# A change to a kernel

A Trainium2 kernel in raw Bass. Each change is traced through the code before it is run; then its result is given, and at the end why.

## The inputs

From the reference program:

~~~python
D_MODEL = 1024
BATCH = 1
SEQ = 256
DEPTH = 1
GRID_W = 64
HEAD_DIM = 64
NA_HEADS = 8
NA_KH_MAX = 8
NA_KW = 16
NA_WIDTH = NA_HEADS * HEAD_DIM
SWA_Q_HEADS = 8
SWA_KV_HEADS = 2
SWA_WINDOW = 128
SWA_BLOCK = 128
SWA_Q_WIDTH = SWA_Q_HEADS * HEAD_DIM
SWA_KV_WIDTH = SWA_KV_HEADS * HEAD_DIM
ROPE_THETA = 500000.0
ROPE_DIM = HEAD_DIM // 4
D_FF = 4 * D_MODEL
IN_WIDTH = 3 * NA_WIDTH + SWA_Q_WIDTH + 2 * SWA_KV_WIDTH + 2 * D_MODEL
IN_SPLITS = [
    NA_WIDTH,
    2 * NA_WIDTH,
    3 * NA_WIDTH,
    3 * NA_WIDTH + SWA_Q_WIDTH,
    3 * NA_WIDTH + SWA_Q_WIDTH + SWA_KV_WIDTH,
    3 * NA_WIDTH + SWA_Q_WIDTH + 2 * SWA_KV_WIDTH,
    3 * NA_WIDTH + SWA_Q_WIDTH + 2 * SWA_KV_WIDTH + D_MODEL,
]
DEEPNORM_ALPHA = (2.0 * DEPTH) ** 0.25
DEEPNORM_BETA = (8.0 * DEPTH) ** -0.25
LN_EPS = 1e-5
MASK_VALUE = -1e30
DEPTH_2 = 2
N_A = DEPTH_2 // 2
N_B = DEPTH_2 - N_A
POOL_WINDOWS = (2, 4, 8, 16)
N_POOL_GROUPS = len(POOL_WINDOWS)
N_KV_HEADS = 4
WINDOW = 128
def setup_inputs(seed=0):
    out = dict(first_inputs(seed))
    for name, value in second_inputs(seed + 1).items():
        if name != "x":
            out[name + "_2"] = value
    return out
def setup_inputs(seed=0):
    import zlib
    import numpy as np
    out = dict(_drawn_inputs(seed))
    spreads = {}
    factors = {'b_in': 6.442,
     'na_rpb': 8.0,
     'swa_sink': 8.0,
     'w_branch_swa': 2.695,
     'b_ff1': 3.956,
     'sinks_2': 3.289,
     'ffn_conv_b_2': 3.724}
    for name, (base, spread) in spreads.items():
        noise = np.random.default_rng([zlib.crc32(name.encode()), seed]).standard_normal(out[name].shape)
        drawn = base * np.exp(spread * noise) if base else spread * noise
        out[name] = __import__('jax').numpy.asarray(drawn.astype(out[name].dtype))
    for name, factor in factors.items():
        out[name] = (out[name] * factor).astype(out[name].dtype)
    return out
~~~

## The kernel

This version passes the check below. Parts that the changes do not touch are left out, as marked.

~~~python
from contextlib import ExitStack
import numpy as np
import concourse.bass as bass
from concourse import mybir
F32 = mybir.dt.float32
F32R = mybir.dt.float32r
I32 = mybir.dt.int32
ALU = mybir.AluOpType
ACT = mybir.ActivationFunctionType
AX_X = mybir.AxisListType.X
P = 128
T = 256
TT = T // P
D = 1024
DC = D // P
HD = 64
# ... lines 17 to 24 left out
ALPHA = float(2.0 ** 0.25)
LN_EPS = 1e-5
RMS_EPS = 1e-6
# ... lines 28 to 34 stand in the diff
U_QKV = 0
U_GATE = U_QKV + 9
U_BRANCH = U_GATE + 8
U_WOUT = U_BRANCH + 4
U_FF = U_WOUT + 4
PAIRS1 = F1 // (2 * P)
U_POOL = U_FF + 2 * PAIRS1
U_GLU0 = U_POOL + 1
PAIRS2 = F2 // (2 * P)
U_KV = U_GLU0 + 3 * PAIRS2
# ... lines 45 to 51 left out
    for base in (U_GLU0, U_GLU1):
# ... lines 53 to 56 left out
UP_INDEX = {n: q for q, n in enumerate(output_tile_units())}
OUT_MOST = 3
LN1, LN2, MIXPRE0, MIXPOST0, FFNPRE0, FFNPOST0, MIXPRE1, MIXPOST1, FFNPRE1, FFNPOST1 = range(10)
S_LN0 = 10
X_LN0, X_O1, X_MIXED, X_LN1, X_POOL, X_FFN0, X_KV, X_Q, X_O2, X_FFN1 = range(10)
# ... lines 62 to 68 left out
    ("conv0", 16 * PAIRS2), ("conv1", 16 * PAIRS2), ("sink1", HEADS_SWA), ("sink2", HEADS_2),
# ... lines 70 to 76 stand in the diff
    for name, w in widths:
# ... lines 78 to 87 left out
        self.eng, self.sem, self.n, self.offset = eng, sem, 0, 0
    def link(self, ins):
        ins.then_inc(self.sem, 1)
        self.n += 1
        self.eng.wait_ge(self.sem, self.n + self.offset)
# ... lines 93 to 98 left out
    def unit(self, n):
        return n
# ... lines 101 to 106 left out
class Looped:
    def __init__(self, i, ups, pairs):
        self.i, self.ups, self.pairs = i, ups, pairs
    def unit(self, n):
        return n + 6 * self.i
    def landed(self, n):
        return 16 * (n // RING + 1) + 32 * self.i
    def up(self, q):
        return q + self.ups * self.i
    def pair(self, j):
# ... lines 117 to 123 stand in the diff
            return ctx.enter_context(nc.sbuf_tensor(name, shape, dt))
        def sem(name):
            return ctx.enter_context(nc.semaphore(name))
        w32 = [sb(f"w32_{s}", [P, UNIT]) for s in range(RING)]
        w_hi = [sb(f"w_hi{s}", [P, UNIT], F32R) for s in range(RING)]
        w_lo = [sb(f"w_lo{s}", [P, UNIT], F32R) for s in range(RING)]
        x_hi = [sb(f"x_hi{s}", [P, DC, T], F32R) for s in range(2)]
        x_lo = [sb(f"x_lo{s}", [P, DC, T], F32R) for s in range(2)]
# ... lines 132 to 135 left out
        ident = sb("ident", [P, P])
# ... lines 137 to 143 left out
        res = sb("res", [P, DC, T])
        proj = sb("proj", [P, 18, T])
        raw = proj[:, 0:DC, :]
        sq = proj[:, DC:2 * DC, :]
        rows = [sb(f"rows{s}", [P, 2 * T]) for s in range(2)]
        stat = sb("stat", [P, 11, 8])
# ... lines 150 to 161 left out
        glu_u = [region[:, k * 2 * (T + 2):(k + 1) * 2 * (T + 2)].rearrange("p (t n) -> p t n", t=2)
                 for k in range(2)]
        glu_c = [region[:, 1056 + k * 2 * T:1056 + (k + 1) * 2 * T].rearrange("p (t n) -> p t n", t=2)
                 for k in range(2)]
        glu_g = region[:, 2080:2080 + 2 * T].rearrange("p (t n) -> p t n", t=2)
# ... lines 167 to 177 stand in the diff
        angle = [scores[0][:, 0:T], scores[0][:, T:2 * T], scores[1][:, 0:T], scores[1][:, T:2 * T]]
        v_tok2 = v_tok[:, :, 0:4 * HD]
# ... lines 180 to 185 stand in the diff
        pos_landed = sem("pos_landed")
# ... lines 187 to 189 left out
        w_lo_ready = sem("w_lo_ready")
        unit_done = sem("unit_done")
        up_read = sem("up_read")
        x_hi_ready = sem("x_hi_ready")
        x_ready = sem("x_ready")
# ... lines 195 to 210 left out
        sq_ready = sem("sq_ready")
        sum_ready = sem("sum_ready")
        mean_ready = sem("mean_ready")
# ... lines 214 to 226 stand in the diff
        rot_ready = sem("rot_ready")
# ... lines 228 to 238 left out
        mixed_ready = sem("mixed_ready")
# ... lines 240 to 245 left out
# ... lines 246 to 252 stand in the diff
        out_stored = sem("out_stored")
        block = ctx.enter_context(nc.Block())
        def pcol(name, c, n=1):
            return par[:, PAR[name] + c:PAR[name] + c + n]
        def pdyn(name, c, n=1):
            return par[:, bass.ds(PAR[name] + c, n)]
        def ccol(name, c=0, n=1):
            return con[:, CON[name] + c:CON[name] + c + n]
        def shifted(handle, width, offset):
            return bass.AP(handle[:, :].tensor, offset + P, [[width, P], [-P, 2], [1, T]])
        def pair_view(ap):
# ... lines 264 to 276 stand in the diff
# ... lines 277 to 282 left out
        def add_squares(engine, e, chain, k, step):
            ins = add_group(engine, e, chain, sq[:, 0:2, :], sq, step, lambda gr: e.wait_ge(sq_ready, 4 * k + gr + 1))
            if ins is not None:
                ins.then_inc(sum_ready, 1)
# ... lines 287 to 318 left out
        def _(pool):
# ... lines 320 to 336 left out
            def residual_plus_bias(bias, fill):
                for c in range(DC):
                    pool.wait_ge(x_ready, DC * fill + c + 1)
                    ins = g.tensor_scalar(res[:, c, :], res[:, c, :], ALPHA, pcol(bias, c), ALU.mult, ALU.add)
                    if c % 2:
                        ins.then_inc(res_b_ready, 1)
# ... lines 343 to 355 stand in the diff
            def add_values(k, wait_group):
                for step in range(1, 4):
                    ins = add_group(g, pool, chain, mean_total(k), raw, step, wait_group)
                ins.then_inc(mean_ready, 1)
            def square_sum(k):
                for step in range(1, 4):
                    add_squares(g, pool, chain, k, step)
# ... lines 363 to 371 left out
            for h in range(16):
# ... lines 373 to 386 stand in the diff
# ... lines 387 to 393 left out
                with pool.Fori(0, (PAIRS2 - 1) // 2) as i:
                    at = Looped(i, 4, 2)
                    product(at, rounds + 1, rounds)
# ... lines 397 to 414 stand in the diff
# ... lines 415 to 421 left out
            def square(k, gr, src, ready=None, value=0):
                if ready is not None:
                    act.wait_ge(ready, value)
                if k:
                    act.wait_ge(stat_done, k)
                a.activation(sq[:, 2 * gr:2 * gr + 2, :], src, ACT.Square).then_inc(sq_ready, 1)
# ... lines 428 to 507 left out
            def squares_of_units(k, units):
                for gr in range(4):
                    if units == U_WO and gr < 3:
                        next_split(STRAIGHT, units + gr)
# ... lines 512 to 526 stand in the diff
                act.wait_ge(unit_done, at.unit(n + 1))
# ... lines 528 to 543 left out
            with act.Fori(0, (PAIRS1 - 4) // 3) as i:
                at = Looped(i, 3, 3)
# ... lines 546 to 560 stand in the diff
                for gr in range(4):
                    wait_added(act, index, gr)
                    name, which = fills[0]
                    for c in (2 * gr, 2 * gr + 1):
                        a.activation(x_hi[which % 2][:, c, :], res[:, c, :], ACT.Copy, scale=pcol(name, c))\
                            .then_inc(x_hi_ready, 1)
                    square(k, gr, res[:, 2 * gr:2 * gr + 2, :])
                for name, which in fills[1:]:
                    for c in range(DC):
                        a.activation(x_hi[which % 2][:, c, :], res[:, c, :], ACT.Copy, scale=pcol(name, c))\
                            .then_inc(x_hi_ready, 1)
# ... lines 572 to 595 left out
            def glu(base, layer):
# ... lines 597 to 600 left out
                with act.Fori(0, GLU_ROUNDS) as i:
                    at = Looped(i, 4, 2)
                    glu_pair(at, base, layer, 3)
# ... lines 604 to 614 stand in the diff
            next_split(STRAIGHT, U_KV)
# ... lines 616 to 628 left out
# ... lines 629 to 635 stand in the diff
                act.wait_ge(out_turned, 2 * t + 1)
                a.activation(out_tok[:, t, 0:2 * T], down[2 * t][:, :], ACT.Copy).then_inc(out_act_ready, 1)
        @block.tensor
        def _(pe):
# ... lines 640 to 644 left out
            def tile(at, n, t, fill, chunks_from=None):
# ... lines 646 to 650 left out
                for c in range(DC):
                    if chunks_from is not None and t == 0:
                        pe.wait_ge(x_ready, chunks_from + c + 1)
                    ins = product(up[s][:, t * T:(t + 1) * T], c * UC + t * P, s, x_hi[fill % 2][:, c, :],
# ... lines 655 to 660 stand in the diff
            def sum_unit(at, n, j, slots, first, last):
                s = n % RING
                pe.wait_ge(w_lo_ready, at.unit(n + 1))
# ... lines 664 to 670 left out
# ... lines 671 to 677 stand in the diff
                            skip_group_check=True)
                if with_mean:
                    pe.wait_ge(mean_ready, k + 1)
                    for t in range(TT):
# ... lines 682 to 697 stand in the diff
                for t in range(TT):
                    ins = nc.tensor.transpose(down[c // 2][:, (c % 2) * T + t * P:(c % 2) * T + (t + 1) * P],
                                              xn_tok[:, t, c * P:(c + 1) * P], ident[:, :])
# ... lines 701 to 707 stand in the diff
                for kc in range(TT):
                    col = (tl % 2) * T + kc * P
# ... lines 710 to 784 left out
            for q in range(4):
# ... lines 786 to 790 left out
                for o in range(4):
                    b = 2 * branch + o // 2
                    if q >= 2 and o % 2 == 0:
                        pe.wait_ge(mixed_ready, o // 2 + 1)
                    for c in range(4):
                        ins = product(down[b][:, (o % 2) * T:(o % 2 + 1) * T], c * 512 + o * P, s,
                                      x_hi[X_O1 % 2][:, 4 * branch + c, :], x_lo[X_O1 % 2][:, 4 * branch + c, :],
# ... lines 798 to 807 stand in the diff
                sum_unit(at, U_FF + 2 * j, j - 1, 3, j == 1, False)
# ... lines 809 to 815 left out
# ... lines 816 to 823 stand in the diff
                pe.wait_ge(x_ready, DC * X_POOL + 2 * gr + 2)
# ... lines 825 to 831 left out
            ins.then_inc(unit_done, 1)
            statistics(MIXPOST0, False)
# ... lines 834 to 840 stand in the diff
                spread(k_pre, False)
# ... lines 842 to 853 left out
                sum_unit(STRAIGHT, base + 3 * PAIRS2 - 1, PAIRS2 - 1, 2, False, True)
# ... lines 855 to 861 stand in the diff
            spread(MIXPRE1, False)
            def partners(n, first_tile):
                pe.wait_ge(up_read, UP_INDEX[n] + 1)
                for t in range(2):
                    ins = m(up[n % RING][:, t * T:(t + 1) * T], ccol("perm2", 0, P), proj[:, first_tile + t, :],
                            start=(t == 0), stop=True, skip_group_check=True)
# ... lines 868 to 936 left out
            for t in range(TT):
                for q in range(2):
# ... lines 939 to 945 stand in the diff
        @block.vector
        def _(dve):
# ... lines 948 to 987 left out
            chain.link(v.tensor_scalar(angle[0], angle[0], ccol("inv_freq2"), None, ALU.mult))
# ... lines 989 to 1002 left out
            chain.link(v.tensor_scalar(sin2[:, :], sin2[:, :], ccol("sign2"), None, ALU.mult))
# ... lines 1004 to 1051 left out
            def denominators(h, with_sink):
                dve.wait_ge(p_ready, h + 1)
                src = small[:, 1, 2 * h:2 * h + 2]
                if with_sink:
                    chain.link(v.tensor_tensor(small[:, 3, 2 * h:2 * h + 2], src, small[:, 2, 2 * h:2 * h + 2], ALU.add))
                    src = small[:, 3, 2 * h:2 * h + 2]
                v.reciprocal(small[:, 4, 2 * h:2 * h + 2], src).then_inc(rden_ready, 1)
            def attention_out(fill, chunk):
                dve.wait_ge(x_hi_ready, hi_count[fill] + chunk + 1)
# ... lines 1061 to 1070 stand in the diff
                    dve.wait_ge(bias_ready, 1)
# ... lines 1072 to 1090 left out
            for half in range(2):
# ... lines 1092 to 1102 left out
                for q in range(2):
                    gr = 2 * half + q
                    dve.wait_ge(x_hi_ready, hi_count[X_MIXED] + gr + 1)
                    v.scalar_tensor_tensor(out=x_lo[X_MIXED % 2][:, 2 * gr:2 * gr + 2, :],
                                           in0=raw[:, 2 * gr:2 * gr + 2, :], scalar=0.5,
# ... lines 1108 to 1138 stand in the diff
            def post_scale(k, g_name, index):
                for c in range(DC):
                    ins = v.scalar_tensor_tensor(out=raw[:, c, :], in0=raw[:, c, :], scalar=pcol(g_name, c),
# ... lines 1142 to 1150 stand in the diff
                        dve.wait_ge(x_hi_ready, hi_count[which] + c + 1)
                        v.scalar_tensor_tensor(out=x_lo[which % 2][:, c, :], in0=res[:, c, :], scalar=pcol(name, c),
                                               in1=x_hi[which % 2][:, c, :].bitcast(F32), op0=ALU.mult,
                                               op1=ALU.subtract).then_inc(x_ready, 1)
            for gr in range(4):
# ... lines 1156 to 1158 left out
                v.tensor_tensor(raw[:, 2 * gr:2 * gr + 2, :], pair_view(up[n % RING][:, :]),
                                res[:, 2 * gr:2 * gr + 2, :], ALU.add).then_inc(up_read, 1)
                if gr < 3:
                    next_split(STRAIGHT, n)
# ... lines 1163 to 1178 stand in the diff
                s = j % 3
# ... lines 1180 to 1206 left out
            dve.wait_ge(res_b_ready, 8)
# ... lines 1208 to 1246 stand in the diff
                    ins = v.tensor_scalar(raw[:, c, :], down[gr][:, (c % 2) * T:(c % 2 + 1) * T],
# ... lines 1248 to 1255 stand in the diff
                first = PAIRS2 * layer
# ... lines 1257 to 1283 left out
                if j == PAIRS2 - 1:
                    next_split(at, units[1])
# ... lines 1286 to 1292 stand in the diff
# ... lines 1293 to 1297 left out
                for j in range(3 + 2 * GLU_ROUNDS, PAIRS2):
# ... lines 1299 to 1311 stand in the diff
                                twice(rows[MIXPRE1 % 2][:, 0:T]), ALU.mult).then_inc(up_read, 1)
                dve.wait_ge(up_read, UP_INDEX[n] + 1)
# ... lines 1314 to 1343 left out
            for gr in range(4):
                n = U_WO + gr
                dve.wait_ge(unit_done, n + 1)
                v.tensor_copy(raw[:, 2 * gr:2 * gr + 2, :], pair_view(up[n % RING][:, :])).then_inc(up_read, 1)
                if gr < 3:
                    next_split(STRAIGHT, n)
# ... lines 1350 to 1361 stand in the diff
# ... lines 1362 to 1382 left out
    for half in range(2):
# ... lines 1384 to 1402 left out
        rows = np.concatenate([i["ffn_conv_w_2"][layer], i["ffn_conv_b_2"][layer][None]])
# ... lines 1404 to 1416 left out
    return np.ascontiguousarray(np.concatenate([blocks[name] for name, _ in PARAM_WIDTHS], axis=1))
def shape_constants():
# ... lines 1419 to 1425 left out
    half = HD // 8
# ... lines 1427 to 1429 left out
    partner1 = np.where(d < half, p + half, np.where(d < 2 * half, p - half, p))[:, 0]
# ... lines 1431 to 1448 stand in the diff
    out[:, :, GRID_W - KW:GRID_W - KW + rpb.shape[2]] = rpb[:, first:first + 2 * GRID_ROWS - 1]
    return np.stack([out[:, :, GRID_W - 1 - c:2 * GRID_W - 1 - c].reshape(HEADS_NA, -1) for c in range(GRID_W)])
def kernel(**inputs):
# ... lines 1452 to 1454 left out
    arrays = {
        "x_in": np.ascontiguousarray(i["x"][0]),
# ... lines 1457 to 1462 stand in the diff
# ... lines 1463 to 1468 left out
~~~

## The check

Each version is built for the chip and then run in the instruction-level simulator with its race detector on. The run must end, and the outputs must be finite and agree with the reference within bounds. A version can fail by a data race, a semaphore race, a deadlock, NaN or inf, wrong values, a read of memory that it has not written, or a refusal by the build. The simulator fills memory that was never written with NaN and refuses most reads of bytes that still belong to an earlier tile.

## Change 1, to the kernel above

~~~diff
--- before.py
+++ after.py
@@ -28,7 +28,8 @@
 MASKED = -1e30
 SCALE = float(HD) ** -0.5
 POOL_WINDOWS = (2, 4, 8, 16)
-PAD = POOL_WINDOWS[-1]
+BAND0 = P + POOL_WINDOWS[-1]
+BAND_W = BAND0 + P
 UNIT = 2048
 UC = UNIT // DC
 RING = 3
@@ -70,7 +71,7 @@
 ]
 CONST_WIDTHS = [
     ("na_mask", GRID_W), ("swa_mask", P + T), ("mask2", P + T), ("cos1", T), ("sin1", T),
-    ("perm1", P), ("perm2", P), ("pool_fix", 4 * PAD), ("inv_freq2", 1), ("sign2", 1),
+    ("perm1", P), ("perm2", P), ("inv_freq2", 1), ("sign2", 1),
 ]
 def offsets(widths):
     at, out = 0, {}
@@ -117,7 +118,7 @@
         return j + self.pairs * self.i
 STRAIGHT = Straight()
 GLU_ROUNDS = (PAIRS2 - 5) // 2
-def build(nc, x, w_stream, params, consts, rpb, positions, out):
+def build(nc, x, w_stream, params, consts, bands, rpb, positions, out):
     ctx = ExitStack()
     with ctx:
         def sb(name, shape, dt=F32):
@@ -167,11 +168,10 @@
         glu_m = region[:, 2592:2592 + 2 * T].rearrange("p (t n) -> p t n", t=2)
         relu_v = glu_m
         gflat = gates[:, :, :].rearrange("p c n -> p (c n)")
-        pooled = gflat[:, 0:DC * (T + PAD)].rearrange("p (c n) -> p c n", c=DC)
-        run_a = gflat[:, DC * (T + PAD):DC * (T + PAD) + 2 * (T + PAD)].rearrange("p (c n) -> p c n", c=2)
-        run_b = gflat[:, DC * (T + PAD) + 2 * (T + PAD):DC * (T + PAD) + 4 * (T + PAD)].rearrange("p (c n) -> p c n", c=2)
+        band = gflat[:, 0:len(POOL_WINDOWS) * BAND_W]
         x_tok = gates[:, 0:8, :].rearrange("p (t c) n -> p t (c n)", t=TT)
         xn_tok = gates[:, 8:16, :].rearrange("p (t c) n -> p t (c n)", t=TT)
+        h_tok = xn_tok
         out_tok = x_tok
         pos_i = probs[0][:, 0:T].bitcast(I32)
         tmp_rot = [gates[:, 12:14, :], gates[:, 14:16, :]]
@@ -180,6 +180,7 @@
         up = [ctx.enter_context(nc.psum_tensor(f"up{b}", [P, 2 * T], F32)) for b in range(RING)]
         aux = ctx.enter_context(nc.psum_tensor("aux", [P, 2 * T], F32))
         down = [ctx.enter_context(nc.psum_tensor(f"down{b}", [P, 2 * T], F32)) for b in range(4)]
+        diff = [*up, aux]
         x_landed = sem("x_landed")
         par_landed = sem("par_landed")
         con_landed = sem("con_landed")
@@ -214,13 +215,21 @@
         stat_done = sem("stat_done")
         var_ready = sem("var_ready")
         rstd_ready = sem("rstd_ready")
-        shift_ready = sem("shift_ready")
         rows_done = sem("rows_done")
         rows_ready = sem("rows_ready")
         scaled_ready = sem("scaled_ready")
         pool_added = sem("pool_added")
         dve_added = sem("dve_added")
-        res_ready = sem("res_ready")
+        mean_done = sem("mean_done")
+        mean_col = sem("mean_col")
+        mean_off = sem("mean_off")
+        normed_ready = sem("normed_ready")
+        res_act_ready = sem("res_act_ready")
+        res_pool_ready = sem("res_pool_ready")
+        band_landed = sem("band_landed")
+        res_turned = sem("res_turned")
+        h_act_ready = sem("h_act_ready")
+        h_dve_ready = sem("h_dve_ready")
         res_b_ready = sem("res_b_ready")
         rot_done = sem("rot_done")
         rot_read = sem("rot_read")
@@ -246,7 +255,7 @@
         mid_f32 = sem("mid_f32")
         mid_hi_ready = sem("mid_hi_ready")
         mid_ready = sem("mid_ready")
-        diff_ready = sem("diff_ready")
+        diff_done = sem("diff_done")
         out_turned = sem("out_turned")
         out_act_ready = sem("out_act_ready")
         out_dve_ready = sem("out_dve_ready")
@@ -264,13 +273,19 @@
             return ap.rearrange("p (t n) -> p t n", t=2)
         def twice(ap):
             return ap.unsqueeze(1).to_broadcast([P, 2, T])
+        hi_count, at_ = {}, 0
+        for f in range(10):
+            hi_count[f] = at_
+            at_ += 4 if f == X_MIXED else DC
+        def hi_ready(fill, c):
+            return hi_count[fill] + (c // 2 if fill == X_MIXED else c) + 1
+        def rows_before(k):
+            return k - (k > MIXPRE0)
         def wait_added(e, index, gr):
-            if index < 2:
-                e.wait_ge((pool_added, dve_added)[gr // 2], 2 * index + gr % 2 + 1)
-            elif gr == 0:
-                e.wait_ge(dve_added, 4 + index - 2 + 1)
+            if gr in (0, 3):
+                e.wait_ge(dve_added, 2 * index + gr // 3 + 1)
             else:
-                e.wait_ge(pool_added, 4 + 3 * (index - 2) + gr)
+                e.wait_ge(pool_added, 2 * index + gr)
         def add_group(engine, e, chain, total, values, step, wait_group):
             if step == 1:
                 wait_group(0)
@@ -343,13 +358,8 @@
             def inverse_root(k, ready):
                 pool.wait_ge(ready, k + 1)
                 g.tensor_tensor(stat[:, k, 2:4], stat[:, k, 0:2], neg_half[:, :], ALU.pow).then_inc(rstd_ready, 1)
-            def shift(k_ln, k):
-                for gr in range(2):
-                    pool.wait_ge(scaled_ready, 4 * k_ln + gr + 1)
-                    g.tensor_tensor(raw[:, 2 * gr:2 * gr + 2, :], raw[:, 2 * gr:2 * gr + 2, :],
-                                    twice(rows[k % 2][:, T:2 * T]), ALU.add).then_inc(pool_added, 1)
             def add_residual(index):
-                for gr in range(1, 4):
+                for gr in (1, 2):
                     pool.wait_ge(scaled_ready, 4 * index + gr + 1)
                     g.tensor_tensor(res[:, 2 * gr:2 * gr + 2, :], res[:, 2 * gr:2 * gr + 2, :],
                                     raw[:, 2 * gr:2 * gr + 2, :], ALU.add).then_inc(pool_added, 1)
@@ -373,14 +383,21 @@
                 normalise(h, [(0, T), (T, 2 * T)])
             add_values(LN1, lambda gr: pool.wait_ge(up_read, UP_INDEX[U_WOUT + gr] + 1))
             inverse_root(LN1, var_ready)
-            shift(0, LN1)
-            residual_plus_bias("b_ff2", X_LN1)
+            for c in range(DC):
+                pool.wait_ge(normed_ready, c + 1)
+                chain.link(g.tensor_scalar(res[:, c, :], raw[:, c, :], pcol("ln1_b", c), ALPHA, ALU.add, ALU.mult))
+                ins = g.tensor_scalar(res[:, c, :], res[:, c, :], 1.0, pcol("b_ff2", c), ALU.mult, ALU.add)
+                if c % 2:
+                    ins.then_inc(res_b_ready, 1)
             add_values(LN2, lambda gr: pool.wait_ge(raw_ready, gr + 1))
             inverse_root(LN2, var_ready)
-            shift(1, LN2)
+            for c in range(4, DC):
+                pool.wait_ge(normed_ready, DC + c + 1)
+                g.tensor_scalar(res[:, c, :], raw[:, c, :], 1.0, pcol("ln2_b", c), ALU.mult, ALU.add)\
+                    .then_inc(res_pool_ready, 1)
             inverse_root(MIXPRE0, var_ready)
             inverse_root(MIXPOST0, var_ready)
-            add_residual(2)
+            add_residual(0)
             square_sum(FFNPRE0)
             inverse_root(FFNPRE0, var_ready)
             def glu_products(rounds):
@@ -397,18 +414,18 @@
                     product(at, rounds + 2, rounds)
             glu_products(0)
             inverse_root(FFNPOST0, var_ready)
-            add_residual(3)
+            add_residual(1)
             square_sum(MIXPRE1)
             inverse_root(MIXPRE1, var_ready)
             for h in range(16, 32):
                 normalise(h, [(0, P), (P, P + T)])
             inverse_root(MIXPOST1, var_ready)
-            add_residual(4)
+            add_residual(2)
             square_sum(FFNPRE1)
             inverse_root(FFNPRE1, var_ready)
             glu_products(PAIRS2)
             inverse_root(FFNPOST1, var_ready)
-            add_residual(5)
+            add_residual(3)
         @block.scalar
         def _(act):
             chain = Chain(act, act_chain)
@@ -512,15 +529,13 @@
                     square(k, gr, raw[:, 2 * gr:2 * gr + 2, :], up_read, UP_INDEX[units + gr] + 1)
                     if units != U_WO and gr < 3:
                         next_split(STRAIGHT, units + gr)
-            def ln_affine(k_ln, g_name, b_name):
-                for gr in range(4):
-                    wait_added(act, k_ln, gr)
-                    for c in (2 * gr, 2 * gr + 1):
-                        ins = a.activation(res[:, c, :], raw[:, c, :], ACT.Identity, bias=pcol(b_name, c),
-                                           scale=pcol(g_name, c))
-                    ins.then_inc(res_ready, 1)
+            act.wait_ge(mixed_ready, 4)
+            act.dma_start(band, bands).then_inc(band_landed, 16)
             squares_of_units(LN1, U_WOUT)
-            ln_affine(0, "ln1_g", "ln1_b")
+            for c in range(DC):
+                act.wait_ge(normed_ready, c + 1)
+                a.activation(x_hi[X_LN1 % 2][:, c, :], raw[:, c, :], ACT.Identity, bias=pcol("ln1_b", c))\
+                    .then_inc(x_hi_ready, 1)
             next_split(STRAIGHT, U_WOUT + 3)
             def relu_square(at, n, j):
                 s = n % RING
@@ -546,15 +561,26 @@
                 for j in range(4, 7):
                     ff_units(at, j)
             squares_of_sum(LN2, 0)
-            ln_affine(1, "ln2_g", "ln2_b")
-            for gr in range(4):
-                square(MIXPRE0, gr, res[:, 2 * gr:2 * gr + 2, :], res_ready, 4 + gr + 1)
+            act.wait_ge(stat_done, MIXPRE0)
+            for c in range(DC):
+                act.wait_ge(normed_ready, DC + c + 1)
+                ins = a.activation(sq[:, c, :], raw[:, c, :], ACT.Square, bias=pcol("ln2_b", c))
+                if c % 2:
+                    ins.then_inc(sq_ready, 1)
+                if c < 4:
+                    a.activation(res[:, c, :], raw[:, c, :], ACT.Identity, bias=pcol("ln2_b", c))\
+                        .then_inc(res_act_ready, 1)
             next_split(STRAIGHT, U_FF + 2 * PAIRS1 - 1)
-            for gr in range(4):
-                act.wait_ge(diff_ready, gr + 1)
-                a.activation(x_hi[X_POOL % 2][:, 2 * gr:2 * gr + 2, :], sq[:, 2 * gr:2 * gr + 2, :], ACT.Copy)\
-                    .then_inc(x_hi_ready, 1)
-            act.wait_ge(x_ready, DC * (X_POOL + 1))
+            act.wait_ge(rstd_ready, MIXPRE0 + 1)
+            for half in range(2):
+                act.wait_ge(res_turned, 2 * half + 1)
+                a.activation(h_tok[:, 0, half * 2 * T:(half + 1) * 2 * T], down[half][:, :], ACT.Copy,
+                             scale=stat[:, MIXPRE0, 2:3]).then_inc(h_act_ready, 1)
+            for c in range(DC):
+                if c % 2 == 0:
+                    act.wait_ge(diff_done, c // 2 + 1)
+                a.activation(x_hi[X_POOL % 2][:, c, :], diff[c // 2][:, (c % 2) * T:(c % 2 + 1) * T], ACT.Copy,
+                             scale=pcol("mix_pre0", c)).then_inc(x_hi_ready, 1)
             squares_of_sum(MIXPOST0, 1)
             next_split(STRAIGHT, U_POOL)
             def fill(k, index, fills):
@@ -604,11 +630,11 @@
                     glu_pair(at, base, layer, 4)
                 for j in range(3 + 2 * GLU_ROUNDS, PAIRS2):
                     glu_pair(STRAIGHT, base, layer, j)
-            fill(FFNPRE0, 2, [("ffn_pre0", X_FFN0)])
+            fill(FFNPRE0, 0, [("ffn_pre0", X_FFN0)])
             glu(U_GLU0, 0)
             squares_of_sum(FFNPOST0, 2)
             next_split(STRAIGHT, U_GLU0 + 3 * PAIRS2 - 1)
-            fill(MIXPRE1, 3, [("kv_g", X_KV), ("mix_pre1", X_Q)])
+            fill(MIXPRE1, 1, [("kv_g", X_KV), ("mix_pre1", X_Q)])
             spans2 = [(0, P), (P, P + T)]
             def sink2(h):
                 return pcol("sink2", h)
@@ -629,7 +655,7 @@
             attention_out(31, X_O2, 7)
             squares_of_units(MIXPOST1, U_WO)
             next_split(STRAIGHT, U_WO + 3)
-            fill(FFNPRE1, 4, [("ffn_pre1", X_FFN1)])
+            fill(FFNPRE1, 2, [("ffn_pre1", X_FFN1)])
             glu(U_GLU1, 1)
             squares_of_sum(FFNPOST1, 3)
             for t in range(TT):
@@ -655,6 +681,25 @@
                                   x_lo[fill % 2][:, c, :], c == 0, c == DC - 1)
                 if t == 1:
                     ins.then_inc(unit_done, 1)
+            def first_unit(n, fill):
+                s = n % RING
+                pe.wait_ge(w_lo_ready, n + 1)
+                if UP_INDEX[n] >= 2:
+                    pe.wait_ge(up_read, UP_INDEX[n] - 1)
+                for c in range(DC):
+                    if c % 2 == 0 or fill != X_MIXED:
+                        pe.wait_ge(x_hi_ready, hi_ready(fill, c))
+                    for w in (w_hi[s], w_lo[s]):
+                        for t in range(2):
+                            m(up[s][:, t * T:(t + 1) * T], w[:, c * UC + t * P:c * UC + (t + 1) * P],
+                              x_hi[fill % 2][:, c, :], start=(c == 0 and t == 0 and w is w_hi[s]), stop=False,
+                              skip_group_check=True)
+                for c in range(DC):
+                    pe.wait_ge(x_ready, DC * fill + c + 1)
+                    for t in range(2):
+                        ins = m(up[s][:, t * T:(t + 1) * T], w_hi[s][:, c * UC + t * P:c * UC + (t + 1) * P],
+                                x_lo[fill % 2][:, c, :], start=False, stop=(c == DC - 1), skip_group_check=True)
+                ins.then_inc(unit_done, 1)
             def unit(at, n, fill, chunks_from=None):
                 tile(at, n, 0, fill, chunks_from)
                 tile(at, n, 1, fill)
@@ -671,7 +716,7 @@
                 ins.then_inc(unit_done, 1)
             def statistics(k, with_mean):
                 if k:
-                    pe.wait_ge(rows_ready, k)
+                    pe.wait_ge(rows_ready, rows_before(k))
                 pe.wait_ge(sum_ready, k + 1)
                 for t in range(TT):
                     ins = m(aux[:, t:t + 1], sq[:, 0, t * P:(t + 1) * P], inv_d[:, :], start=(t == 0), stop=True,
@@ -682,16 +727,17 @@
                         ins = m(aux[:, 2 + t:3 + t], mean_total(k)[:, 0, t * P:(t + 1) * P], inv_d[:, :], start=False,
                                 stop=True, skip_group_check=True)
                 ins.then_inc(stat_done, 1)
+            def spread_column(out_ap, k, col):
+                for t in range(TT):
+                    ins = m(out_ap[:, t * P:(t + 1) * P], stat[:, k, col + t:col + t + 1].to_broadcast([P, P]), ident[:, :],
+                            start=True, stop=True, skip_group_check=True)
+                return ins
             def spread(k, with_mean):
+                if with_mean:
+                    pe.wait_ge(mean_col, k + 1)
+                    spread_column(down[0], k, 6).then_inc(mean_done, 1)
                 pe.wait_ge(rstd_ready, k + 1)
-                if with_mean:
-                    pe.wait_ge(shift_ready, k + 1)
-                for q in range(2 if with_mean else 1):
-                    for t in range(TT):
-                        ins = m(aux[:, q * T + t * P:q * T + (t + 1) * P],
-                                stat[:, k, 2 + 2 * q + t:3 + 2 * q + t].to_broadcast([P, P]), ident[:, :],
-                                start=True, stop=True, skip_group_check=True)
-                ins.then_inc(rows_done, 1)
+                spread_column(aux, k, 2).then_inc(rows_done, 1)
             pe.wait_ge(const_ready, 1)
             pe.wait_ge(xn_ready, 2)
             for c in range(DC):
@@ -701,7 +747,10 @@
                 if c % 2:
                     ins.then_inc(ln0_turned, 1)
             for n in range(U_QKV, U_GATE):
-                unit(STRAIGHT, n, X_LN0, 0 if n == 0 else None)
+                if n == 0:
+                    first_unit(n, X_LN0)
+                else:
+                    unit(STRAIGHT, n, X_LN0)
             pe.wait_ge(up_read, 6)
             pe.wait_ge(x_ready, DC)
             for tl in range(4):
@@ -798,10 +847,13 @@
                                       c == 0 and o % 2 == 0, c == 3)
                 ins.then_inc(unit_done, 1)
             for gr in range(4):
-                unit(STRAIGHT, U_WOUT + gr, X_MIXED, DC * X_MIXED if gr == 0 else None)
+                if gr == 0:
+                    first_unit(U_WOUT, X_MIXED)
+                else:
+                    unit(STRAIGHT, U_WOUT + gr, X_MIXED)
             statistics(LN1, True)
             spread(LN1, True)
-            unit(STRAIGHT, U_FF, X_LN1, DC * X_LN1)
+            first_unit(U_FF, X_LN1)
             def ff_units(at, j):
                 unit(at, U_FF + 2 * j - 1, X_LN1)
                 pe.wait_ge(mid_ready, at.pair(j))
@@ -816,8 +868,30 @@
             sum_unit(STRAIGHT, U_FF + 2 * PAIRS1 - 1, PAIRS1 - 1, 3, False, True)
             statistics(LN2, True)
             spread(LN2, True)
+            for half in range(2):
+                for t in range(TT):
+                    for c in range(4):
+                        if t == 0:
+                            pe.wait_ge((res_act_ready, res_pool_ready)[half], c + 1)
+                        ins = nc.tensor.transpose(down[2 * t + half][:, c * P:(c + 1) * P],
+                                                  res[:, 4 * half + c, t * P:(t + 1) * P], ident[:, :])
+                    ins.then_inc(res_turned, 1)
             statistics(MIXPRE0, False)
-            spread(MIXPRE0, False)
+            pe.wait_ge(band_landed, 16)
+            pe.wait_ge(up_read, UP_INDEX[U_GLU0])
+            pe.wait_ge(var_ready, MIXPRE0 + 1)
+            for c in range(DC):
+                gr = c // 2
+                if c % 4 == 0:
+                    pe.wait_ge(h_act_ready, c // 4 + 1)
+                    pe.wait_ge(h_dve_ready, c // 4 + 1)
+                col = (c % 2) * T
+                m(diff[gr][:, col:col + BAND0], h_tok[:, 0, c * P:(c + 1) * P], band[:, gr * BAND_W:gr * BAND_W + BAND0],
+                  start=(c % 2 == 0), stop=False, skip_group_check=True)
+                ins = m(diff[gr][:, col + P:col + T], h_tok[:, 1, c * P:(c + 1) * P],
+                        band[:, gr * BAND_W + BAND0:(gr + 1) * BAND_W], start=False, stop=True, skip_group_check=True)
+                if c % 2:
+                    ins.then_inc(diff_done, 1)
             n = U_POOL
             pe.wait_ge(w_lo_ready, n + 1)
             for gr in range(4):
@@ -834,7 +908,7 @@
             spread(MIXPOST0, False)
             def glu(base, fill, k_pre, k_post):
                 layer = (U_GLU0, U_GLU1).index(base)
-                unit(STRAIGHT, base, fill, DC * fill)
+                first_unit(base, fill)
                 tile(STRAIGHT, base + 1, 0, fill)
                 statistics(k_pre, False)
                 tile(STRAIGHT, base + 1, 1, fill)
@@ -855,7 +929,7 @@
                 statistics(k_post, False)
                 spread(k_post, False)
             glu(U_GLU0, X_FFN0, FFNPRE0, FFNPOST0)
-            unit(STRAIGHT, U_KV, X_KV, DC * X_KV)
+            first_unit(U_KV, X_KV)
             tile(STRAIGHT, U_KV + 1, 0, X_KV)
             statistics(MIXPRE1, False)
             tile(STRAIGHT, U_KV + 1, 1, X_KV)
@@ -939,7 +1013,7 @@
                     b = 2 * t + q
                     for c in range(4):
                         if t == 0 and c % 2 == 0:
-                            wait_added(pe, 5, 2 * q + c // 2)
+                            wait_added(pe, 3, 2 * q + c // 2)
                         ins = nc.tensor.transpose(down[b][:, c * P:(c + 1) * P],
                                                   res[:, 4 * q + c, t * P:(t + 1) * P], ident[:, :])
                     ins.then_inc(out_turned, 1)
@@ -1061,10 +1135,6 @@
                 bank = (down[3], aux)[chunk % 2]
                 v.tensor_tensor(x_lo[fill % 2][:, chunk, :], bank[:, 0:T], x_hi[fill % 2][:, chunk, :].bitcast(F32),
                                 ALU.subtract).then_inc(x_ready, 1)
-            hi_count, at_ = {}, 0
-            for f in range(10):
-                hi_count[f] = at_
-                at_ += 4 if f in (X_MIXED, X_LN1, X_POOL) else DC
             spans1 = [(0, T), (T, 2 * T)]
             def scores1(h):
                 if h == 0:
@@ -1108,31 +1178,32 @@
                                            in1=x_hi[X_MIXED % 2][:, 2 * gr:2 * gr + 2, :].bitcast(F32),
                                            op0=ALU.mult, op1=ALU.subtract).then_inc(x_ready, 2)
                 next_split(STRAIGHT, U_BRANCH + 2 * half + 1)
-            def norm_rows(k, with_mean, eps):
+            def rows_out(k):
+                dve.wait_ge(rows_done, rows_before(k) + 1)
+                v.tensor_copy(rows[k % 2][:, 0:T], aux[:, 0:T]).then_inc(rows_ready, 1)
+                dve.wait_ge(rows_ready, rows_before(k) + 1)
+            def norm_rows(k):
                 dve.wait_ge(stat_done, k + 1)
-                if with_mean:
-                    chain.link(v.tensor_copy(stat[:, k, 6:8], aux[:, 2:4]))
-                    chain.link(v.tensor_tensor(stat[:, k, 4:6], stat[:, k, 6:8], stat[:, k, 6:8], ALU.mult))
-                    chain.link(v.scalar_tensor_tensor(out=stat[:, k, 0:2], in0=stat[:, k, 4:6], scalar=-1.0,
-                                                      in1=aux[:, 0:2], op0=ALU.mult, op1=ALU.add))
-                    v.tensor_scalar(stat[:, k, 0:2], stat[:, k, 0:2], 0.0, eps, ALU.max, ALU.add).then_inc(var_ready, 1)
-                    dve.wait_ge(rstd_ready, k + 1)
-                    v.scalar_tensor_tensor(out=stat[:, k, 4:6], in0=stat[:, k, 6:8], scalar=-1.0,
-                                           in1=stat[:, k, 2:4], op0=ALU.mult, op1=ALU.mult).then_inc(shift_ready, 1)
-                else:
-                    v.tensor_scalar(stat[:, k, 0:2], aux[:, 0:2], eps, None, ALU.add).then_inc(var_ready, 1)
-                width = 2 * T if with_mean else T
-                dve.wait_ge(rows_done, k + 1)
-                v.tensor_copy(rows[k % 2][:, 0:width], aux[:, 0:width]).then_inc(rows_ready, 1)
-                dve.wait_ge(rows_ready, k + 1)
-            def ln_scale(k, k_ln):
+                v.tensor_scalar(stat[:, k, 0:2], aux[:, 0:2], RMS_EPS, None, ALU.add).then_inc(var_ready, 1)
+                rows_out(k)
+            def layer_norm(k, g_name):
+                dve.wait_ge(stat_done, k + 1)
+                v.tensor_copy(stat[:, k, 6:8], aux[:, 2:4]).then_inc(mean_col, 1)
+                dve.wait_ge(mean_col, k + 1)
+                chain.link(v.tensor_tensor(stat[:, k, 4:6], stat[:, k, 6:8], stat[:, k, 6:8], ALU.mult))
+                chain.link(v.scalar_tensor_tensor(out=stat[:, k, 0:2], in0=stat[:, k, 4:6], scalar=-1.0,
+                                                  in1=aux[:, 0:2], op0=ALU.mult, op1=ALU.add))
+                v.tensor_scalar(stat[:, k, 0:2], stat[:, k, 0:2], 0.0, LN_EPS, ALU.max, ALU.add).then_inc(var_ready, 1)
+                dve.wait_ge(mean_done, k + 1)
                 for gr in range(4):
                     v.tensor_tensor(raw[:, 2 * gr:2 * gr + 2, :], raw[:, 2 * gr:2 * gr + 2, :],
-                                    twice(rows[k % 2][:, 0:T]), ALU.mult).then_inc(scaled_ready, 1)
-                for gr in range(2, 4):
-                    dve.wait_ge(scaled_ready, 4 * k_ln + gr + 1)
-                    v.tensor_tensor(raw[:, 2 * gr:2 * gr + 2, :], raw[:, 2 * gr:2 * gr + 2, :],
-                                    twice(rows[k % 2][:, T:2 * T]), ALU.add).then_inc(dve_added, 1)
+                                    twice(down[0][:, 0:T]), ALU.subtract).then_inc(mean_off, 1)
+                rows_out(k)
+                for c in range(DC):
+                    dve.wait_ge(mean_off, 4 * k + c // 2 + 1)
+                    v.scalar_tensor_tensor(out=raw[:, c, :], in0=raw[:, c, :], scalar=pcol(g_name, c),
+                                           in1=rows[k % 2][:, 0:T], op0=ALU.mult, op1=ALU.mult).then_inc(normed_ready, 1)
+                    yield c
             def square_sum(k):
                 for step in range(1, 4):
                     add_squares(v, dve, chain, k, step)
@@ -1142,9 +1213,10 @@
                                                  in1=rows[k % 2][:, 0:T], op0=ALU.mult, op1=ALU.mult)
                     if c % 2:
                         ins.then_inc(scaled_ready, 1)
-                    if c == 3:
-                        dve.wait_ge(scaled_ready, 4 * index + 1)
-                        v.tensor_tensor(res[:, 0:2, :], res[:, 0:2, :], raw[:, 0:2, :], ALU.add).then_inc(dve_added, 1)
+                    if c in (1, DC - 1):
+                        dve.wait_ge(scaled_ready, 4 * index + c // 2 + 1)
+                        v.tensor_tensor(res[:, c - 1:c + 1, :], res[:, c - 1:c + 1, :], raw[:, c - 1:c + 1, :], ALU.add)\
+                            .then_inc(dve_added, 1)
             def lower(fills):
                 for name, which in fills:
                     for c in range(DC):
@@ -1163,16 +1235,16 @@
                 if gr >= 2:
                     add_squares(v, dve, chain, LN1, gr - 1)
             add_squares(v, dve, chain, LN1, 3)
-            norm_rows(LN1, True, LN_EPS)
-            ln_scale(LN1, 0)
-            for gr in range(4):
-                dve.wait_ge(res_ready, gr + 1)
-                v.tensor_copy(x_hi[X_LN1 % 2][:, 2 * gr:2 * gr + 2, :], res[:, 2 * gr:2 * gr + 2, :])\
-                    .then_inc(x_hi_ready, 1)
-                dve.wait_ge(x_hi_ready, hi_count[X_LN1] + gr + 1)
-                v.tensor_tensor(x_lo[X_LN1 % 2][:, 2 * gr:2 * gr + 2, :], res[:, 2 * gr:2 * gr + 2, :],
-                                x_hi[X_LN1 % 2][:, 2 * gr:2 * gr + 2, :].bitcast(F32), ALU.subtract)\
-                    .then_inc(x_ready, 2)
+            def lower_ln1(c):
+                dve.wait_ge(x_hi_ready, hi_ready(X_LN1, c))
+                v.scalar_tensor_tensor(out=x_lo[X_LN1 % 2][:, c, :], in0=raw[:, c, :], scalar=pcol("ln1_b", c),
+                                       in1=x_hi[X_LN1 % 2][:, c, :].bitcast(F32), op0=ALU.add, op1=ALU.subtract)\
+                    .then_inc(x_ready, 1)
+            for c in layer_norm(LN1, "ln1_g"):
+                if c >= 2:
+                    lower_ln1(c - 2)
+            lower_ln1(DC - 2)
+            lower_ln1(DC - 1)
             next_split(STRAIGHT, U_WOUT + 3)
             def relu_square(at, n, j):
                 dve.wait_ge(mid_hi_ready, at.pair(j + 1))
@@ -1208,39 +1280,25 @@
             sums_out(U_FF, U_FF + 2 * PAIRS1 - 1,
                      lambda gr: v.tensor_tensor(raw[:, 2 * gr:2 * gr + 2, :], pair_view(down[gr][:, :]),
                                                 res[:, 2 * gr:2 * gr + 2, :], ALU.add), LN2)
-            norm_rows(LN2, True, LN_EPS)
-            ln_scale(LN2, 1)
+            for c in layer_norm(LN2, "ln2_g"):
+                if c >= 6:
+                    add_squares(v, dve, chain, MIXPRE0, c - 5)
+            add_squares(v, dve, chain, MIXPRE0, 3)
             for k in range(2):
-                v.memset(glu_u[k][:, :, 0:2], 0.0)
-            chain.link(v.memset(pooled[:, :, 0:PAD], 0.0))
-            square_sum(MIXPRE0)
-            norm_rows(MIXPRE0, False, RMS_EPS)
+                ins = v.memset(glu_u[k][:, :, 0:2], 0.0)
+            chain.link(ins)
+            dve.wait_ge(stat_done, MIXPRE0 + 1)
+            v.tensor_scalar(stat[:, MIXPRE0, 0:2], aux[:, 0:2], RMS_EPS, None, ALU.add).then_inc(var_ready, 1)
+            dve.wait_ge(rstd_ready, MIXPRE0 + 1)
+            for half in range(2):
+                dve.wait_ge(res_turned, 2 * half + 2)
+                v.tensor_scalar(h_tok[:, 1, half * 2 * T:(half + 1) * 2 * T], down[2 + half][:, :],
+                                stat[:, MIXPRE0, 3:4], None, ALU.mult).then_inc(h_dve_ready, 1)
             for c in range(DC):
-                ins = v.scalar_tensor_tensor(out=pooled[:, c, PAD:], in0=res[:, c, :], scalar=pcol("mix_pre0", c),
-                                             in1=rows[MIXPRE0 % 2][:, 0:T], op0=ALU.mult, op1=ALU.mult)
-            chain.link(ins)
-            for gr, window in enumerate(POOL_WINDOWS):
-                if gr:
-                    dve.wait_ge(diff_ready, gr)
-                src, start = pooled[:, 2 * gr:2 * gr + 2, :], 0
-                width = 1
-                while width < window:
-                    dst = run_b if (width in (1, 4)) else run_a
-                    lo = start + width
-                    chain.link(v.tensor_tensor(dst[:, :, lo:], src[:, :, lo:], src[:, :, start:T + PAD - width], ALU.add))
-                    src, start = dst, lo
-                    width *= 2
-                chain.link(v.tensor_tensor(src[:, :, PAD:2 * PAD], src[:, :, PAD:2 * PAD],
-                                           ccol("pool_fix", gr * PAD, PAD).unsqueeze(1).to_broadcast([P, 2, PAD]),
-                                           ALU.mult))
-                v.scalar_tensor_tensor(out=sq[:, 2 * gr:2 * gr + 2, :], in0=src[:, :, PAD:], scalar=1.0 / window,
-                                       in1=pooled[:, 2 * gr:2 * gr + 2, PAD:], op0=ALU.mult, op1=ALU.subtract)\
-                    .then_inc(diff_ready, 1)
-            for gr in range(4):
-                dve.wait_ge(x_hi_ready, hi_count[X_POOL] + gr + 1)
-                v.tensor_tensor(x_lo[X_POOL % 2][:, 2 * gr:2 * gr + 2, :], sq[:, 2 * gr:2 * gr + 2, :],
-                                x_hi[X_POOL % 2][:, 2 * gr:2 * gr + 2, :].bitcast(F32), ALU.subtract)\
-                    .then_inc(x_ready, 2)
+                dve.wait_ge(x_hi_ready, hi_ready(X_POOL, c))
+                v.scalar_tensor_tensor(out=x_lo[X_POOL % 2][:, c, :], in0=diff[c // 2][:, (c % 2) * T:(c % 2 + 1) * T],
+                                       scalar=pcol("mix_pre0", c), in1=x_hi[X_POOL % 2][:, c, :].bitcast(F32),
+                                       op0=ALU.mult, op1=ALU.subtract).then_inc(x_ready, 1)
             next_split(STRAIGHT, U_FF + 2 * PAIRS1 - 1)
             def pool_scaled(gr):
                 for c in (2 * gr, 2 * gr + 1):
@@ -1248,8 +1306,8 @@
                                           pcol("pool_scale", c), None, ALU.mult)
                 return ins
             sums_out(U_POOL, U_POOL, pool_scaled, MIXPOST0)
-            norm_rows(MIXPOST0, False, RMS_EPS)
-            post_scale(MIXPOST0, "mix_post0", 2)
+            norm_rows(MIXPOST0)
+            post_scale(MIXPOST0, "mix_post0", 0)
             lower([("ffn_pre0", X_FFN0)])
             next_split(STRAIGHT, U_POOL)
             def glu_pair(at, base, layer, j, k_pre):
@@ -1286,7 +1344,7 @@
                     next_split(at, base + 3 * j + 1)
             def glu(base, layer, k_pre, k_post):
                 next_split(STRAIGHT, base)
-                norm_rows(k_pre, False, RMS_EPS)
+                norm_rows(k_pre)
                 for j in range(3):
                     glu_pair(STRAIGHT, base, layer, j, k_pre)
                 with dve.Fori(0, GLU_ROUNDS) as i:
@@ -1299,13 +1357,13 @@
                     glu_pair(STRAIGHT, base, layer, j, k_pre)
                 sums_out(base, base + 3 * PAIRS2 - 1,
                          lambda gr: v.tensor_copy(raw[:, 2 * gr:2 * gr + 2, :], pair_view(down[gr][:, :])), k_post)
-                norm_rows(k_post, False, RMS_EPS)
+                norm_rows(k_post)
             glu(U_GLU0, 0, FFNPRE0, FFNPOST0)
-            post_scale(FFNPOST0, "ffn_post0", 3)
+            post_scale(FFNPOST0, "ffn_post0", 1)
             lower([("kv_g", X_KV), ("mix_pre1", X_Q)])
             next_split(STRAIGHT, U_GLU0 + 3 * PAIRS2 - 1)
             next_split(STRAIGHT, U_KV)
-            norm_rows(MIXPRE1, False, RMS_EPS)
+            norm_rows(MIXPRE1)
             def projected(n, tiles):
                 dve.wait_ge(unit_done, n + 1)
                 v.tensor_tensor(proj[:, tiles:tiles + 2, :], pair_view(up[n % RING][:, :]),
@@ -1350,12 +1408,12 @@
                 if gr >= 2:
                     add_squares(v, dve, chain, MIXPOST1, gr - 1)
             add_squares(v, dve, chain, MIXPOST1, 3)
-            norm_rows(MIXPOST1, False, RMS_EPS)
-            post_scale(MIXPOST1, "mix_post1", 4)
+            norm_rows(MIXPOST1)
+            post_scale(MIXPOST1, "mix_post1", 2)
             lower([("ffn_pre1", X_FFN1)])
             next_split(STRAIGHT, U_WO + 3)
             glu(U_GLU1, 1, FFNPRE1, FFNPOST1)
-            post_scale(FFNPOST1, "ffn_post1", 5)
+            post_scale(FFNPOST1, "ffn_post1", 3)
             for t in range(TT):
                 dve.wait_ge(out_turned, 2 * t + 2)
                 v.tensor_copy(out_tok[:, t, 2 * T:4 * T], down[2 * t + 1][:, :]).then_inc(out_dve_ready, 1)
@@ -1431,18 +1489,22 @@
     partner2 = np.where(d < HD // 2, p + HD // 2, p - HD // 2)[:, 0]
     eye = np.eye(P)
     inv2 = (1.0 / np.power(np.float32(10000.0), np.arange(0, HD, 2, dtype=np.float32) / np.float32(HD))).astype(np.float32)
-    t16 = np.arange(PAD)
-    fix = np.concatenate([w / np.minimum(t16 + 1, w) for w in POOL_WINDOWS])
     table = {
         "na_mask": masked((ck >= start) & (ck < start + KW)),
         "swa_mask": masked(np.abs(j - p) <= 128),
         "mask2": masked((p - k2 >= 0) & (p - k2 < 128)),
         "cos1": np.cos(ang), "sin1": np.sin(ang) * np.where(d < half, -1.0, 1.0),
         "perm1": eye[partner1].T, "perm2": eye[partner2].T,
-        "pool_fix": np.broadcast_to(fix, (P, 4 * PAD)),
         "inv_freq2": inv2[d[:, 0] % (HD // 2)][:, None], "sign2": np.where(d < HD // 2, -1.0, 1.0),
     }
     return np.ascontiguousarray(np.concatenate([table[name] for name, _ in CONST_WIDTHS], axis=1).astype(np.float32))
+def pool_bands():
+    tok, out = np.arange(T)[:, None], np.arange(T)[None, :]
+    parts = []
+    for window in POOL_WINDOWS:
+        band = ((tok <= out) & (tok > out - window)) / np.minimum(out + 1, window) - (tok == out)
+        parts += [band[:P, :BAND0], band[P:, P:]]
+    return np.ascontiguousarray(np.concatenate(parts, axis=1).astype(np.float32))
 def rpb_windows(rpb):
     out = np.zeros((HEADS_NA, 2 * GRID_ROWS - 1, 2 * GRID_W - 1), rpb.dtype)
     first = rpb.shape[1] // 2 - (GRID_ROWS - 1)
@@ -1457,6 +1519,7 @@
         "w_stream": weight_stream(i),
         "params": parameters(i),
         "consts": shape_constants(),
+        "bands": pool_bands(),
         "rpb": rpb_windows(i["na_rpb"][0]),
         "positions": np.ascontiguousarray(i["positions_2"][0]),
     }
~~~

### Trace

1. The diff, in order.
- `PAD` becomes `BAND0`=144, `BAND_W`=272; `pool_fix` leaves the constants; `bands` joins `build` and the arrays.
- `band` (4*272=1088 columns of `gflat`), `h_tok = xn_tok`, `diff = [*up, aux]`.
- Semaphores: `shift_ready`, `res_ready`, `diff_ready` go; `mean_*`, `normed_ready`, `res_act_ready`, `res_pool_ready`, `band_landed`, `res_turned`, `h_*_ready`, `diff_done` come.
- `hi_count`, `rows_before`, `wait_added` recount.
- Pool: LN1 and LN2 affine, residual indices 0..3, groups 1 and 2.
- ACT: band DMA, `x_hi` for LN1, squares of MIXPRE0, half of `h_tok`, `x_hi` for POOL.
- PE: `first_unit`, mean spread into `down[0]`, transposes of `res`, band products.
- DVE: `layer_norm`, `rows_out`, `lower_ln1`, other half of `h_tok`, `x_lo` for POOL.
- Host: `pool_bands`.

2. Shapes and arithmetic of the band. `band[:P, :BAND0]` is 128x144 and `band[P:, P:]` is 128x128, so four windows give 128x1088, which matches the SBUF view. Token 127 with window 16 reaches output 142, inside 144. The stationary operand is `h_tok[:, 0, c*P:...]`, tokens by channels, so the product is channels by output tokens. The weight is 1/min(out+1, window) less the identity, and gain `mix_pre0` follows per channel on ACT and DVE. Chunks 0,1 use window 2 and chunks 6,7 window 16, as the removed loop did.

3. Do the PSUM start bits come out right there? For c=0 `start=True` clears the whole bank and writes 0..143; the second product with `start=False` covers 128..255, adding on 128..143 and overwriting 144..255. For c=1, columns 256..399 have clear bits and are overwritten, then likewise. The Trainium skill's PSUM page says exactly this of bits cleared per bank. `first_unit` starts only at c=0, t=0, `w_hi`; t=1 then meets clear bits. Its three product terms equal the hi*hi, lo*hi, hi*lo of split arithmetic.

4. Counts. `rows_before`: k=0,1,2,3,4 gives 0,1,2,2,3. `rows_out` runs for LN1, LN2, MIXPOST0, so `rows_done` wants 1, 2, 3; PE increments in the same order. `statistics(2)` wants `rows_ready` 2, reached. `scaled_ready` gives four per `post_scale`; index 0 waits 1 and 4, index 3 waits 13 and 16. `dve_added` 2 per index (groups 0, 3), `pool_added` 2 (groups 1, 2): `wait_added(pe, 3, 3)` wants 8, present. `res_b_ready` still receives four from the LN1 loop, for the wait on 8.

5. `x_hi_ready`: LN1 and POOL now add 8 each, and `hi_count` keeps 4 only for X_MIXED: bases 0, 8, 16, 20, 28, 36. `first_unit(U_WOUT, X_MIXED)` waits 17, 18, 19, 20 at even c. `x_ready` stays eight per fill, LN1 and POOL now by ones. The printed later waits read the same table.

6. Who writes `gates` between the DMA and the band read? The DMA follows `act.wait_ge(mixed_ready, 4)`. The PE waits `mixed_ready` 1 and 2 for half 1's reuse of `down`, which fits two per half; the line that increments it is left out. The band takes columns 0..1087, `h_tok` 2048..4095, so they are disjoint. `pe.wait_ge(band_landed, 16)` precedes the products. The form of the DRAM argument is in left-out lines.

7. LN order. DVE copies `aux[:, 2:4]`, `mean_col` lets PE write `down[0]`, DVE reads `aux[:, 0:2]` and increments `var_ready`; PE writes `aux` only after `rstd_ready`, behind that. Is `down[0]` free? For LN2 its sums were read into `raw` by `sums_out`, on which the statistics depend. Normed chunk 0 waits only `mean_off` 4k+1; could transposes overwrite `down[0]` while groups 1..3 are subtracted? The subtractions precede the `rows` copy on the strict FIFO of VectorE, and DVE waits `rows_ready` from that copy before `normed_ready`. That closes it.

8. Could the interleaved generator deadlock? At c=6 step 1 of `add_squares` needs sq groups 0 and 1, that is ACT at c=3, hence `normed_ready` 8+4, already given. At c=7 step 2 needs chunk 5; step 3 needs chunk 7, after the loop. ACT there waits only `stat_done` 2 and `normed_ready`. `lower_ln1(c-2)` needs `x_hi` of a chunk normed two trips before. No cycle.

9. `res` and `raw`. For LN1 Pool reads `raw`, links, then finishes `res`; DVE waits `res_b_ready` 8 before `sums_out` rewrites `raw`. For LN2 ACT writes `res` 0..3 and Pool 4..7; PE waits `res_act_ready` or `res_pool_ready` c+1. `res_turned` goes 1..4 as banks `down[0]`, `down[2]`, `down[1]`, `down[3]`; ACT takes 1 and 3 with `down[half]`, DVE 2 and 4 with `down[2+half]`. Scales are token columns 2 and 3. Later adds into `res` follow `scaled_ready`, behind those transposes.

10. Banks of `diff`. PE waits `up_read` at `UP_INDEX[U_GLU0]`, every earlier up unit read, and `var_ready` 3, so `aux` statistics have been taken. `statistics(MIXPOST0)` rewrites `aux` after U_POOL, whose waits are `x_ready` up to 8*4+8, each `x_lo` write having read `diff` behind ACT's. U_POOL's target is in left-out lines; `pool_scaled` reads `down[gr]`, drained under `h_act_ready` and `h_dve_ready` 2.

11. ACT and DVE share a `diff` bank: after `x_hi_ready` for c=0 DVE reads `diff[0][:, 0:256]` while ACT may read `diff[0][:, 256:512]`. The Trainium skill's PSUM page says that even two reads by different engines in one bank and quadrant collide on silicon. Is it a race in the check? Both are reads, of disjoint columns, and no value depends on their order; the printed lines do not show whether the simulator's detector counts that pair. This stays the chief doubt.

12. Operands: Pool touches only SBUF (`raw`, `res`); DVE has at most one PSUM tensor in each new op; PSUM outputs are F32. `first_unit` waits `up_read` at index less one, so the unit two back is read.

13. Weighing: no count, alias or cycle fails. The riskiest new access is the PE write of `aux` as `diff[3]`, closed by `pe.wait_ge(var_ready, MIXPRE0 + 1)`; the shared-bank read of step 11 is the remaining hazard. The forecast is a pass, with a bank conflict as the likeliest alternative.

Verdict before the run: it passes the check (chance of passing: 69 in 100).

### Result

The version failed with a data race.

~~~text
PsumBankConflict: PSUM bank conflict (core 0): DVE READ(up0) and the earlier Activation READ(up0) both use PSUM bank 0, partitions 0-31, and nothing orders them: the earlier instruction is Activation instruction #254 and engine DVE is only synchronized with Activation instructions through #253.
Prior Instruction I-953 : ACT Activation out=[dt.float32r@x_hi0_set+256:[[2048, 128], [1, 256]]] in=[dt.float32@up0_set+256:[[512, 128], [1, 256]], 0, dt.float32@par_set+131:[[586, 128], [1, 1]], 0] func=ActivationFunctionType.Copy  update:S[x_hi_ready]++1
Current Instruction I-7255 : DVE TensorScalarPtr wait:S[x_hi_ready]>=29 out=[dt.float32r@x_lo0_set:[[2048, 128], [1, 256]]] in=[dt.float32@up0_set:[[512, 128], [1, 256]], dt.float32@par_set+130:[[586, 128], [1, 1]], dt.float32@x_hi0_set:[[2048, 128], [1, 256]]] op0=AluOpType.mult reverse0=False op1=AluOpType.subtract reverse1=False apply_transpose=False is_tensor_scalar_addr=False is_scalar_tensor_tensor=True is_tensor_tensor_scan=False negate_second_output=False  update:S[x_ready]++1
~~~

## Trying a fix

Step 11 found it: `x_hi_ready` at 29 proves only Activation #253, chunk 0, while I-953 still reads columns 256..511 of `up0` and I-7255 reads 0..255. The wait must count both chunks of each `diff` bank: 30, 32, 34, 36.

~~~diff
--- before.py
+++ after.py
@@ -1296,5 +1296,5 @@
                                 stat[:, MIXPRE0, 3:4], None, ALU.mult).then_inc(h_dve_ready, 1)
             for c in range(DC):
-                dve.wait_ge(x_hi_ready, hi_ready(X_POOL, c))
+                dve.wait_ge(x_hi_ready, hi_ready(X_POOL, c | 1))
                 v.scalar_tensor_tensor(out=x_lo[X_POOL % 2][:, c, :], in0=diff[c // 2][:, (c % 2) * T:(c % 2 + 1) * T],
                                        scalar=pcol("mix_pre0", c), in1=x_hi[X_POOL % 2][:, c, :].bitcast(F32),
~~~

`c | 1` makes both DVE reads of a bank follow both Activation reads, in all four `diff` banks. Activation waits only for `diff_done` inside this loop, so no cycle arises, and the last count, 28 + 8 = 36, is reached. PE still reuses `aux` and the `up` banks behind `x_ready`. The remaining risk is a later fault that this stop hid, in the residual counts or `first_unit`; the printed counts agree, so a pass is likelier. Chance of passing: 85 in 100.

The patched version passed the check.

The pass confirms that the longer wait removes the reported conflict and that no later fault was hidden behind it in the check; the patched version was not run on a chip. It cures the fault. At odd `c` the wait is unchanged. Given up is DVE's even-chunk read beside ACT's odd-chunk read of one bank; work in different `diff` banks may still overlap. The printed lines show no second place to mend.

## Why change 1 failed

The deciding rule is that two engines may not touch one PSUM bank and quadrant with nothing to order them, reads and disjoint columns included. The PSUM page of the Trainium skill gives it.

The hazard is real on a chip if the reads overlap in time: that page reports `PSUM_COLLISION` for a ScalarE read against a VectorE read on 20 of 20 executes, with mostly wrong data.

On a chip. This kernel: not run. Before the change the differences lay in `sq`, in SBUF, so this loop had no bank to share.

The trace in hindsight. Step 11 had the exact pair, then left it as a doubt because both are reads, the columns are disjoint and the detector's treatment was unknown. The rule it cited already answered the first two grounds: it names reads against reads and excuses only a different quadrant or bank. "no value depends on their order" holds for which read comes first, but it does not clear the pair: by the same page, reads that overlap in time can return wrong data. How the detector treats the pair was indeed not printed.

That nothing orders the pair could be read from the code: `hi_ready(X_POOL, c)` counts a single chunk, and ACT has no wait between its even and odd chunk. Step 13 still forecast a pass, with this hazard as the likeliest alternative.

Step 5 recounted the `x_hi_ready` bases correctly, but asked only whether a chunk was ready, never whether its bank was free. Step 10 treated the `diff` banks for PE writes and later reuse only.

To carry over. When a change lets two engines use one PSUM bank and quadrant, as in moving a two-engine drain from SBUF to PSUM, check that something orders every access by one engine before or after each access by the other, reads of other columns included. A wait that covers only the chunk being consumed may not be enough.
